# A change to a kernel

A Trainium2 kernel in raw Bass. Each change is traced through the code before it is run; then its result is given, and at the end why.

## The inputs

From the reference program:

~~~python
D_MODEL = 1024
BATCH = 1
SEQ = 512
DEPTH = 1
CHUNK = 64
LEFT_CHUNKS = 8
HEAD_DIM = 64
N_HEADS_A = 8
N_HEADS_B = 8
WIDTH_A = N_HEADS_A * HEAD_DIM
WIDTH_B = N_HEADS_B * HEAD_DIM
MAX_REL = 128
N_REL = 2 * MAX_REL + 1
QUERY_BLOCK = 128
D_FF = 2816
CONV_WIDTH = 3
IN_WIDTH = 3 * WIDTH_A + 3 * WIDTH_B + 2 * D_MODEL
EPS = 1e-6
PLE_DIM = 256
HG_HEADS = 4
HG_DK = 128
HG_DV = 128
HG_KW = HG_HEADS * HG_DK
HG_VW = HG_HEADS * HG_DV
HG_CHUNK = 64
FOX_HEADS = 8
FOX_DH = 64
FOX_W = FOX_HEADS * FOX_DH
FOX_BLOCK = 128
D_FF_2 = ((-(-8 * D_MODEL // 3) + 255) // 256) * 256
OFF_HG_Q = 0
OFF_HG_F = OFF_HG_Q + HG_KW
OFF_HG_I = OFF_HG_F + HG_KW
OFF_HG_G = OFF_HG_I + HG_VW
OFF_FOX_Q = OFF_HG_G + HG_VW
OFF_FOX_K = OFF_FOX_Q + FOX_W
OFF_FOX_V = OFF_FOX_K + FOX_W
OFF_FOX_F = OFF_FOX_V + FOX_W
OFF_GATE = OFF_FOX_F + FOX_HEADS
IN_COLS = OFF_GATE + 2 * D_MODEL
_drawn_inputs = setup_inputs
def setup_inputs(seed=0):
    out = dict(first_inputs(seed))
    for name, value in second_inputs(seed + 1).items():
        if name != "x":
            out[name + "_2"] = value
    return out
def setup_inputs(seed=0):
    import zlib
    import numpy as np
    out = dict(_drawn_inputs(seed))
    spreads = {}
    factors = {'norm1_g': 5.031,
     'q_norm_g': 8.0,
     'k_norm_g': 8.0,
     'rel_bias': 4.553,
     'norm2_g': 3.615,
     'ffn_conv_b': 7.32,
     'norm_mix_g_2': 6.45,
     'hg_lb_logits_2': 8.0,
     'hg_onorm_g_2': 8.0,
     'fox_q_norm_g_2': 21.637,
     'fox_k_norm_g_2': 8.0,
     'norm_ffn_g_2': 18.077,
     'norm_ple_g_2': 64.0,
     'p_2': 2.67,
     'w_ple_gate_2': 3.974,
     'w_ple_proj_2': 2.673}
    for name, (base, spread) in spreads.items():
        noise = np.random.default_rng([zlib.crc32(name.encode()), seed]).standard_normal(out[name].shape)
        drawn = base * np.exp(spread * noise) if base else spread * noise
        out[name] = __import__('jax').numpy.asarray(drawn.astype(out[name].dtype))
    for name, factor in factors.items():
        out[name] = (out[name] * factor).astype(out[name].dtype)
    return out
~~~

## The kernel

This version passes the check below. Parts that the changes do not touch are left out, as marked.

~~~python
import concourse.bass as bass
from concourse import mybir
from contextlib import ExitStack
F32 = mybir.dt.float32
F32R = mybir.dt.float32r
U32 = mybir.dt.uint32
ALU = mybir.AluOpType
ACT = mybir.ActivationFunctionType
AX = mybir.AxisListType
P = 128
S = 512
TB = S // P
D = 1024
DC = D // P
FF = 2816
FC = FF // P
NH = 8
HD = 64
HH = 4
CH = 64
NREL = 257
EPS = 1e-6
NEG = -1e30
SPLIT_SLOTS = 8
RAW_SLOTS = 4
LEVELS = (32, 16, 8, 4, 2, 1)
PAIRS = NH // 2
STEPS = TB * PAIRS
ADDED = 6
LAG = 2
class Phase:
    def __init__(self, name, kc, groups):
        self.name, self.kc, self.groups = name, kc, groups
PHASES = [Phase(*a) for a in (
    ("qB", 8, 1), ("kB", 8, 1), ("vB", 8, 1), ("qA", 8, 1), ("kA", 8, 1), ("vA", 8, 1),
    ("gateB", 8, 2), ("branchB", 4, 2), ("gateA", 8, 2), ("branchA", 4, 2), ("out1", 8, 2),
    ("up1", 8, 11), ("down1", 22, 2),
    ("hf", 8, 1), ("hq", 8, 1), ("hi", 8, 1), ("hg", 8, 1), ("fq", 8, 1), ("fk", 8, 1), ("fv", 8, 1),
    ("gateH", 8, 2), ("branchH", 4, 2), ("gateF", 8, 2), ("branchF", 4, 2), ("out2", 8, 2),
    ("up2", 8, 11), ("down2", 22, 2), ("pproj", 2, 2), ("pgate", 8, 2))]
PH = {}
_slot = _group = 0
for _p in PHASES:
    _p.slot0, _p.group0 = _slot, _group
    _slot += _p.kc * _p.groups
    _group += _p.groups
    PH[_p.name] = _p
SLOTS = _slot
OWNER = {name: "adad" for name in ("qB", "kB", "vB", "qA", "kA", "vA", "hi", "fq", "fk", "fv")}
OWNER |= {name: "aaaa" for name in ("gateB", "gateA", "gateH", "gateF", "pgate", "hq", "hf", "hg")}
OWNER |= {name: "dddd" for name in ("branchB", "branchA", "branchH", "branchF", "out1", "out2",
                                    "down1", "down2", "up1")}
OWNER["up2"] = "aadd"
OWNER["pproj"] = "adad"
def taken_before(name, g, who):
    total = 0
    for p in PHASES:
        per = OWNER[p.name].count(who)
        if p.name == name:
            return g * per + total if per else total
        total += per * p.groups
    raise KeyError(name)
def previous_group(name, g):
    if g:
        return name, g - 1
    i = PHASES.index(PH[name])
    return (PHASES[i - 1].name, PHASES[i - 1].groups - 1) if i else None
def first_bank(name, g):
    return 4 if (name, g) in (("down1", 0), ("down2", 0), ("pproj", 1)) else 0
def by_tile(name, g):
    return 4 if name in ("out1", "out2", "down1", "down2", "pgate") and g == 1 else 1
def make_schedule():
    s = []
    def run(names, plan=(), fill=True):
        behind = {}
        for at, step in plan:
            behind.setdefault(at, []).append(step)
        n = 0
        for name in names:
            name, _, only = name.partition(":")
            p = PH[name]
            for g in range(p.groups) if not only else [int(only)]:
                for k in range(p.kc):
                    s.append(("slot", name, g, k))
                    if fill and k < p.kc - by_tile(name, g):
                        s.append(("fill", name, g, k))
                    if k == p.kc - 1 and (by_tile(name, g) == 1 or name == "pgate"):
                        s.append(("take", name, g, 0, 4))
                        if fill:
                            s.append(("fill", name, g, k))
                    s.extend(behind.pop(n, ()))
                    n += 1
        assert not behind, behind
    def attention(kind, first, last):
        room = [min(i, STEPS - 1) % TB + 3 for i in range(STEPS + LAG + 1)]
        return [(first + sum(room[:i]) * (last - first + 1) // sum(room), ("att", kind, i))
                for i in range(len(room))]
    def head_norms(q, k, first, first_k):
        tiles = [(at + n, x, n) for x, at in ((q, first), (k, first_k)) for n in range(4)]
        return sorted([(at + 2, ("scale", x, n)) for at, x, n in tiles]
                      + [(at, ("square", x, n)) for at, x, n in tiles], key=lambda x: x[0])
    def residual(name, norm, plan=(), meanwhile=None):
        run([name + ":0"])
        run([name + ":1"], [(1 + j // 2, (what, norm, j)) for j in range(4) for what in ("x_square", "x_add")]
            + list(plan))
        s.extend([("take", name, 1, 0, 1), ("x_square", norm, 4),
                  ("take", name, 1, 1, 2), ("x_square", norm, 5), ("x_add", norm, 4),
                  ("take", name, 1, 2, 3), ("x_square", norm, 6), ("x_add", norm, 5),
                  ("take", name, 1, 3, 4), ("sumsq", norm, 0), ("x_square", norm, 7),
                  ("sumsq", norm, 6), ("sumsq", norm, 7)] + [("warm", norm)] * (meanwhile is None))
        fills = [("fill", name, 1, k) for k in range(PH[name].kc - by_tile(name, 1), PH[name].kc)]
        s.append(("norm", norm, 0))
        if meanwhile:
            run([meanwhile], fill=False)
            name, _, g = meanwhile.partition(":")
            fills += [("fill", name, int(g), k) for k in range(PH[name].kc)]
        s.extend([*fills[:2], ("norm", norm, 1), *fills[2:]])
    s.append(("start",))
    s.extend([("sumsq", 0, 0), ("vec", 0), ("warm", 0), ("norm", 0, 0), ("prefill", 4), ("prefill", 5),
              ("norm", 0, 1), ("prefill", 6), ("prefill", 7)])
    run(["qB", "kB", "vB", "qA", "kA", "vA", "gateB", "branchB", "gateA"],
        [(16, ("vec", 1))] + attention("B", 19, 47) + head_norms("qA", "kA", 49, 53) + attention("A", 59, 85))
    run(["branchA"])
    residual("out1", 1)
    s.append(("up", "up1"))
    residual("down1", 2, [(4, ("foxw",))])
    levels = []
    for x in range(7):
        levels.append((2 + 3 * x, ("hg_mm", x)))
        if x < 5:
            levels.append((2 + 3 * x, ("hg_prep", x + 1)))
        levels.append((2 + 3 * x, ("hg_merge", x)))
# ... lines 133 to 148 left out
SCHEDULE = make_schedule()
def transposed(i):
    if not 0 <= i < STEPS:
        return ()
    return (1,) if i % TB < 2 else (0, 1)
def transposed_before(i, unit):
    return sum(len(transposed(j)) for j in range(i)) + transposed(i).index(unit)
def finished_pair(i):
    j = i - LAG - TB
    return j // TB if j >= 0 and j % TB == 0 and j // TB < PAIRS else None
def bank_uses():
    use, count = {}, [0] * 8
    def take(key, bank):
        use[key] = (bank, count[bank])
        count[bank] += 1
# ... lines 164 to 167 left out
        elif x[0] in ("vec", "warm"):
# ... lines 169 to 210 left out
USE = bank_uses()
def square_indices():
    index, n = {}, 0
    for x in SCHEDULE:
        if x[0] == "x_square" and x[2] > 0:
            n += 1
            index[("x_add" if x[2] < ADDED else "sumsq", *x[1:])] = n
        elif x[0] == "square":
            n += 1
            index[("scale", *x[1:])] = n
    return index
SQUARE = square_indices()
CONSUMER = {n: step for step, n in SQUARE.items()}
SUMMED = [step for step in SQUARE if step[0] != "x_add"]
def two_block_kernel(nc, a, out):
    ctx = ExitStack()
    with ctx:
        KB = 1024
        base = nc.sbuf_base
        base += -base % (2 * KB)
        at = [base]
        def place(name, shape, dt=F32, offset=None):
            n = 4
            for d in shape[1:]:
                n *= d
            if offset is None:
                offset = at[0]
                at[0] += n + (-n % 64)
            return nc.alloc_sbuf_tensor_at(name, shape, dt, offset=offset)
        xT = place("xT", [P, DC, S])
        h_hi = place("h_hi", [P, DC, S], F32R)
        h_lo = place("h_lo", [P, DC, S], F32R)
# ... lines 243 to 252 left out
        vec = place("vec", [P, 53 + 176])
# ... lines 254 to 268 left out
        U = at[0] + (-at[0] % (2 * KB))
        assert U + 112 * KB <= nc.sbuf_usable_end, (U, nc.sbuf_usable_end)
        def u(name, kb, shape, dt=F32):
            return place(name, shape, dt, offset=U + kb * KB)
        work = [u(f"work{i}", 96 + 2 * i, [P, S]) for i in range(8)]
        sq_ring = [work[6], work[7]]
        sq_sum = work[4]
        xtok = u("xtok", 0, [P, TB, D])
        x_squares = u("x_squares", 48, [P, TB, D])
        vrows = u("vrows", 16, [P, 3, P])
        rb = u("rb", 58, [NH, NREL])
        rb_ext = u("rb_ext", 60, [NH, 640])
        qk1 = {"qB": u("qB", 0, [P, 4, S]), "kB": u("kB", 8, [P, 4, S]), "qA": u("qA", 24, [P, 4, S]),
               "kA": u("kA", 32, [P, 4, S]), "fq": u("fq", 72, [P, 4, S]), "fk": u("fk", 80, [P, 4, S])}
        vtok = {"vB": u("vB", 16, [P, 4, S]), "vA": u("vA", 40, [P, 4, S]),
                "fv": u("fv", 88, [P, 4, S]), "hi": u("hv", 24, [P, 4, S])}
        bias_mask = u("bias_mask", 48, [P, NH, S])
        yB = (u("yB_hi", 64, [P, 4, S], F32R), u("yB_lo", 72, [P, 4, S], F32R))
        yA = (u("yA_hi", 80, [P, 4, S], F32R), u("yA_lo", 88, [P, 4, S], F32R))
        keep = [u(f"keep{i}", 80 + 2 * i, [P, S]) for i in range(2)]
        after = [u(f"after{i}", 84 + 2 * i, [P, S]) for i in range(2)]
        sig_halves = {"gateB": (0, 8), "gateA": (64, 72), "gateH": (56, 64), "gateF": (48, 16), "pgate": (16, 24)}
        sig = {name: [u(f"{name}{i}", kb, [P, 4, S]) for i, kb in enumerate(v)] for name, v in sig_halves.items()}
        probs_t = {}
        for kind, kb in (("B", 88), ("A", 16), ("F", 40)):
            apart, skip = (104 - kb) // 2, (96 - kb) // 2
            both = u(f"probs_t{kind}", 112 - 4 * apart, [P, 2, apart, S])
            probs_t[kind] = both[:, :, skip:skip + TB, :]
        g_hi = u("g_hi", 0, [P, FC, S], F32R)
        g_lo = u("g_lo", 44, [P, FC, S], F32R)
        acc = u("acc", 88, [P, 4, S])
        hq = u("hq", 0, [P, HH, S])
        hk = u("hk", 8, [P, HH, S])
        hb = u("hb", 16, [P, HH, S])
# ... lines 303 to 319 left out
        ps = [ctx.enter_context(nc.psum_tensor(f"bank{i}", [P, S], F32)) for i in range(8)]
        bias_dram = nc.dram_tensor("bias_ext", (NH, 640), F32, kind="Internal").ap()
        c_dram = nc.dram_tensor("c_neg", (NH, S), F32, kind="Internal").ap()
        def sem(name):
            return ctx.enter_context(nc.semaphore(name))
# ... lines 325 to 340 left out
        x_ready = sem("x_ready")
# ... lines 342 to 345 left out
        hf_ready, hhi_ready = sem("hf_ready"), sem("hhi_ready")
        hlo_ready = [sem("hlo_even"), sem("hlo_odd")]
        qkrs_ready = sem("qkrs_ready")
        qk_ready = {n: sem(f"{n}_ready") for n in ("qA", "kA", "fq", "fk")}
        A = {kind: {n: sem(f"{n}{kind}") for n in (
            "sc_done", "s_ready", "e_ready", "r_ready", "p_ready", "tr_done", "pv_done", "yhi", "ylo")}
            for kind in "BAF"}
        A["B"] |= {n: sem(f"{n}B") for n in ("keep_ready", "beta_ready", "after_ready")}
        mix_ready, mixhi_ready, mixlo_ready = sem("mix_ready"), sem("mixhi_ready"), sem("mixlo_ready")
# ... lines 355 to 364 left out
        out_ready, out_full = sem("out_ready"), sem("out_full")
        def gate(name, j):
            return sig[name][j // 4][:, j % 4, :]
        def of_level(lev, t):
            if lev == 6:
                return t
            m = LEVELS[lev]
            return t.rearrange("p (n w) -> p n w", w=2 * m)[:, :, m:]
        def in_query_order(name, n, bank):
            if name != "qA":
                return qk1[name][:, n, :], bank
            return (qk1[name][:, n, :].rearrange("p (b t) -> p b t", t=P)[:, :, ::-1],
                    bank.rearrange("p (b t) -> p b t", t=P))
        def x_out(e, odd, copy):
            for j in (4 + odd, odd, 2 + odd, 6 + odd):
                e.wait_ge(xt_done, j + 1)
                copy(xT[:, j, :], ps[j][:, :])
                if j >= 4:
                    e.nop().then_inc(bank_free[j], 1)
        def h_rest(e, norm, j):
            e.wait_ge(hhi_ready, norm * DC + j + 1)
            e.tensor_tensor(h_lo[:, j, :], work[j % 2][:, :], h_hi[:, j, :].bitcast(F32), ALU.subtract).then_inc(hlo_ready[j % 2], 1)
        def h_done(e, norm, j):
            e.wait_ge(hlo_ready[j % 2], (norm * DC + j) // 2 + 1)
        def kinds(kind):
            return {"B": ("qB", "kB", "vB", yB), "A": ("qA", "kA", "vA", yA), "F": ("fq", "fk", "fv", yF)}[kind]
        def slots_used(e, name, g, k):
            p = PH[name]
            if k == p.kc - 1:
                e.wait_ge(tile_done, (g + (p.group0 + 1)) * 4)
            else:
                before = p.slot0 - p.group0
                e.wait_ge(slot_used, g * (p.kc - 1) + (before + k + 1))
        def tile_ready(e, name, g, n):
            e.wait_ge(tile_done, g * 4 + (PH[name].group0 * 4 + n + 1))
        def tile_taken(e, name, g, n):
            who = OWNER[name][n]
            e.wait_ge(taken[who], taken_before(name, g, who) + (OWNER[name][:n + 1].count(who)))
        def bank_wait(e, key):
            b, n = USE[key]
            if n:
                e.wait_ge(bank_free[b], n)
            return ps[b]
# ... lines 408 to 432 left out
        def _(e):
# ... lines 434 to 436 left out
            def small_loads():
# ... lines 438 to 440 left out
                for i, n in enumerate(("q_norm_g", "k_norm_g", "fox_q_norm_g_2", "fox_k_norm_g_2")):
                    yield e.dma_start(vrows[40 + i:41 + i, 0, :].rearrange("a (t c) -> a t c", t=2),
                                a[n][:, None, :].to_broadcast([1, 2, HD])).then_inc(vec_full, 16)
                yield e.dma_start(vrows[44:45, 0, :], a["hg_onorm_g_2"]).then_inc(vec_full, 16)
                yield e.dma_start(vrows[45:53, 0, :], a["hg_lb_logits_2"].rearrange("a (r c) -> (a r) c", c=P)).then_inc(vec_full, 16)
# ... lines 446 to 455 left out
            def load(name, g, k, s):
                pos = (PH[name].slot0 + (g * PH[name].kc if isinstance(g, int) else 0) + k)
                if not (isinstance(g, int) and pos < RAW_SLOTS):
                    e.wait_ge(hi_full, s - (RAW_SLOTS - 1))
                    e.wait_ge(lo_full, s - (RAW_SLOTS - 1))
                pos %= RAW_SLOTS
                parts = source(name, k, g)
                for cols, src in parts:
                    dst = w_raw[:, pos, cols]
                    if name == "up1":
                        dst = dst.rearrange("p (t c) -> p t c", t=2)
                    e.dma_start(dst, src).then_inc(raw_full[pos], 32 // len(parts))
            for i, p in enumerate(PHASES):
                if p.name in ("up1", "up2"):
                    with e.Fori(0, p.groups) as g:
                        for k in range(p.kc):
                            load(p.name, g, k, g * p.kc + (p.slot0 + k))
                else:
                    for g in range(p.groups):
                        for k in range(p.kc):
                            load(p.name, g, k, p.slot0 + g * p.kc + k)
                            if p.name == "kB" or p.name == "vB" or (p.name == "qB" and k >= RAW_SLOTS):
                                next(small, None)
                if p.name == "qA":
                    e.wait_ge(rb_ready, 1)
                    e.dma_start(bias_dram, rb_ext[:, :]).then_inc(scratch_full, 16)
                    e.wait_ge(scratch_full, 16)
                    e.dma_start(bias_mask[:, :, :], bass.AP(bias_dram.tensor, 0, [[1, P], [640, NH], [1, S]])).then_inc(bias_full, 16)
                if p.name == "up2":
                    h_done(e, 3, DC - 2)
                    h_done(e, 3, DC - 1)
                    e.dma_start(ptok[:, :, :], a["p_2"][0, 0].rearrange("(t p) c -> p t c", p=P)).then_inc(p_full, 16)
            for j in range(8):
# ... lines 489 to 493 left out
        def _(e):
            seq = [0]
            def link(ins):
                seq[0] += 1
                ins.then_inc(pool_seq, 1)
                e.wait_ge(pool_seq, seq[0])
            def lo(pos, s):
                e.wait_ge(hi_full, s + 1)
                e.tensor_tensor(w_lo[:, pos % SPLIT_SLOTS, :], w_raw[:, pos % RAW_SLOTS, :],
                                w_hi[:, pos % SPLIT_SLOTS, :].bitcast(F32), ALU.subtract).then_inc(lo_full, 1)
# ... lines 504 to 525 left out
            for x in SCHEDULE:
# ... lines 527 to 544 left out
                elif x[0] == "att" and x[1] == "B" and x[2] < STEPS:
                    n = (x[2] % TB + 1) * P
                    for i in (2 * x[2], 2 * x[2] + 1):
                        e.wait_ge(A["B"]["beta_ready"], i + 1)
                        e.wait_ge(A["B"]["after_ready"], i + 1)
                        w = work[i % 4]
                        e.tensor_tensor(w[:, 0:n], w[:, 0:n], after[i % 2][:, 0:n], ALU.mult).then_inc(A["B"]["p_ready"], 1)
                elif x[0] == "hg_decay":
                    e.wait_ge(x_ready, 3 * DC)
# ... lines 554 to 562 left out
        def tokens_of(t, kind):
            v = t.rearrange("p (b t) -> p b t", t=P)
            return v[:, :, ::-1] if kind == "A" else v
        def ring_free(e, kind, i):
            if i >= LAG:
                e.wait_ge(A[kind]["tr_done"], transposed_before(i - LAG, transposed(i - LAG)[-1]) + 1)
        def transposes_out(e, kind, i, unit, copy):
            a_, c = A[kind], i % TB + 1
# ... lines 571 to 573 left out
            if pair:
                e.wait_ge(a_["pv_done"], pair)
            if c <= 2:
                o = probs_t[kind][:, :, 0:c, q]
# ... lines 578 to 581 left out
        def att_act(e, kind, i):
            a_ = A[kind]
            n = (i % TB + 1) * P
            if i < STEPS and kind == "B":
                ring_free(e, kind, i)
                for h in range(2):
# ... lines 588 to 590 left out
                    if i:
                        e.wait_ge(a_["after_ready"], j - 1)
                    e.activation(keep[h][:, 0:n], ps[b][:, 0:n], ACT.Sigmoid, scale=-1.0).then_inc(a_["keep_ready"], 1)
                    e.activation(work[j % 4][:, 0:n], ps[b][:, 0:n], ACT.Sigmoid).then_inc(a_["beta_ready"], 1)
                    e.wait_ge(a_["beta_ready"], j + 1)
# ... lines 596 to 606 left out
            if pair is not None:
                e.wait_ge(a_["pv_done"], pair + 1)
                b, use = USE[("out", kind, pair)]
                y = kinds(kind)[3]
                e.activation(tokens_of(y[0][:, pair, :], kind), ps[b][:, :].rearrange("p (b t) -> p b t", t=P),
                             ACT.Copy).then_inc(a_["yhi"], 1)
            if i < STEPS and kind != "B":
                k = 0 if kind == "A" else 1
                e.wait_ge(a_["r_ready"], i + 1)
                for j in (2 * i, 2 * i + 1):
                    ring = work[j % 4][:, 0:n]
                    e.activation(ring, ring, ACT.Copy, scale=rinv[:, k, j:j + 1]).then_inc(a_["p_ready"], 1)
        def conv_col(tap, tile, half):
            return bass.ds(tile + (53 + 44 * tap + FC * half), 1) if not isinstance(tile, int) else \
                slice(53 + 44 * tap + FC * half + tile, 54 + 44 * tap + FC * half + tile)
        def up_act(e, name, hi):
            p, q = PH[name], up_sem[name]
            def group(g, u_):
# ... lines 625 to 629 left out
                if name == "up1":
                    for n in range(4):
# ... lines 632 to 634 left out
                        e.activation(acc[:, n, :], ps[banks + n][:, :], ACT.Identity,
                                     bias=vec[:, conv_col(3, g * 2 + n % 2, n // 2)],
                                     scale=vec[:, conv_col(2, g * 2 + n % 2, n // 2)]).then_inc(q["first"], 1)
                    for n in range(2):
                        e.wait_ge(taken["d"], taken_before(name, g, "d") + n + 1)
# ... lines 640 to 646 left out
                for n in range(2):
                    e.wait_ge(q["prod"], g * 2 + n + 1)
                    dst = g_hi[:, bass.ds(g * 2 + n, 1), :].rearrange("p a t -> p (a t)")
                    e.wait_ge(const_ready, 2)
                    e.activation(dst, acc[:, n, :], ACT.Copy).then_inc(q["hi"], 1)
            up_groups(e, p, group)
        def up_groups(e, p, group):
            group(0, 0)
            group(1, 1)
            with e.Fori(1, p.groups // 2) as it:
                group(it * 2, 0)
                group(it * 2 + 1, 1)
            group(p.groups - 1, 0)
        @block.scalar
        def _(e):
            seq = [0]
            def link(ins):
                seq[0] += 1
                ins.then_inc(act_seq, 1)
                e.wait_ge(act_seq, seq[0])
            def hi(pos, s, name=None, g=None, k=None):
                r = pos % RAW_SLOTS
                e.wait_ge(raw_full[r], (s - pos) * (32 // RAW_SLOTS) + 32 * (pos // RAW_SLOTS + 1))
                if name:
                    slots_used(e, name, g, k)
                e.activation(w_hi[:, pos % SPLIT_SLOTS, :], w_raw[:, r, :], ACT.Copy).then_inc(hi_full, 1)
            table = [None]
            def uses(name):
                if table[0] != name:
                    e.preload_act_table_set(name + "_and_others")
                table[0] = name
            sq_n = [0]
            def squares_used(n):
                step = CONSUMER[n]
                if step[0] == "x_add":
                    e.wait_ge(added, step[2] + ADDED * (step[1] - 1) + 1)
                else:
                    e.wait_ge(sq_used, SUMMED.index(step) + 1)
            def square(src):
                n = sq_n[0]
                sq_n[0] += 1
                if n >= 2:
                    squares_used(n - 1)
                e.activation(sq_ring[n % 2][:, :], src, ACT.Square).then_inc(sq_ready, 1)
            for x in SCHEDULE:
# ... lines 692 to 715 left out
                elif what == "norm":
# ... lines 717 to 725 left out
                    for j in range(4 * x[2], 4 * x[2] + 4):
                        e.wait_ge(hf_ready, x[1] * DC + j + 1)
                        e.activation(h_hi[:, j, :], work[j % 2][:, :], ACT.Copy).then_inc(hhi_ready, 1)
                elif what == "take":
                    _, name, g, first, end = x
# ... lines 731 to 734 left out
                    for n in range(first, end):
# ... lines 736 to 739 left out
                        if name in ("qB", "kB", "qA", "kA", "fq", "fk"):
                            o, i_ = in_query_order(name, n, bank)
                            e.activation(o, i_, ACT.Copy, scale=HD ** -0.5 if name == "qB" else 1.0).then_inc(taken["a"], 1)
                        elif name in vtok:
                            e.activation(vtok[name][:, n, :], bank, ACT.Copy).then_inc(taken["a"], 1)
                        elif name in sig:
                            e.activation(gate(name, 4 * g + n), bank, ACT.Sigmoid).then_inc(taken["a"], 1)
                        elif name in ("hq", "hg"):
                            dst = hq if name == "hq" else hgate
                            e.activation(dst[:, n, :], bank, ACT.Silu).then_inc(taken["a"], 1)
                        elif name == "hf":
                            e.activation(hk[:, n, :], bank, ACT.Sigmoid).then_inc(taken["a"], 1)
                        elif name == "pproj":
                            link(e.activation(pproj[:, 4 * g + n, :], bank, ACT.Copy))
                            e.nop().then_inc(taken["a"], 1)
                            if first_bank(name, g) == 4:
                                e.nop().then_inc(bank_free[4 + n], 1)
                    if name in ("branchA", "branchF"):
                        for n in range(4):
                            j = 4 * g + n
                            e.wait_ge(mix_ready, (DC if name == "branchF" else 0) + j + 1)
                            e.activation(h_hi[:, j, :], gate("gateA" if name == "branchA" else "gateF", j), ACT.Copy).then_inc(mixhi_ready, 1)
                elif what == "square":
                    if x[1:] == ("qA", 0):
                        e.wait_ge(A["B"]["pv_done"], PAIRS)
                    tile_taken(e, x[1], 0, x[2])
                    square(qk1[x[1]][:, x[2], :])
                elif what == "scale":
                    _, name, n = x
                    uses("natural_log_exp")
                    b, use = USE[x]
                    count = {"qA": 0, "kA": 4, "fq": 8, "fk": 12}[name] + n
                    t = work[4 + n % 2]
                    if count >= 2:
# ... lines 774 to 785 left out
                elif what == "foxw":
                    e.wait_ge(small_full, 32)
                    e.activation(wf_hi[:, :, :], wf_raw[:, :, :], ACT.Copy).then_inc(ff["w_hi"], 1)
                elif x == ("foxf", 1):
                    uses("natural_log_exp")
# ... lines 791 to 818 left out
                elif what == "hg_kt":
                    for h in range(HH):
                        e.wait_ge(hgs["kt_done"], h + 1)
                        b, use = USE[("kt", h)]
                        e.activation(hKt[:, h, :], ps[b][:, :], ACT.Copy).then_inc(bank_free[b], 1)
                elif what == "hg_out":
                    if x[1] < TB:
# ... lines 826 to 835 left out
                    if x[1] > 0:
                        pr = x[1] - 1
                        e.wait_ge(hgs["y"], pr + 1)
                        e.activation(yH[0][:, :, pr * P:(pr + 1) * P], work[2 + pr % 2][:, :].rearrange("p (h t) -> p h t", h=HH),
                                     ACT.Copy).then_inc(hgs["yhi"], 1)
                elif what == "pT":
                    for c in range(2):
                        b, use = USE[("pT", c)]
                        e.wait_ge(p_done, c + 1)
                        e.activation(pT_hi[:, c, :], ps[b][:, :], ACT.Copy).then_inc(p_hi, 1)
        def take_dve(e, name, g, first, end, link):
            if name == "pgate":
                for n in range(4):
                    j = 4 * g + n
                    tile_taken(e, "pgate", g, n)
                    tile_taken(e, "pproj", g, n)
                    e.wait_ge(xback_ready, j + 1)
                    link(e.tensor_tensor(otok[:, j, :], pproj[:, j, :], gate("pgate", j), ALU.mult))
                    e.tensor_tensor(otok[:, j, :], otok[:, j, :], xback[:, j, :], ALU.add).then_inc(out_ready, 1)
                return
            for n in range(first, end):
# ... lines 857 to 863 left out
                    e.tensor_scalar(o, i_, HD ** -0.5 if name == "qB" else 1.0, None,
                                    ALU.mult).then_inc(taken["d"], 1)
                elif name in vtok:
                    e.tensor_copy(vtok[name][:, n, :], ps[n][:, :]).then_inc(taken["d"], 1)
                elif name == "pproj":
                    link(e.tensor_copy(pproj[:, j, :], bank))
                    e.nop().then_inc(taken["d"], 1)
                    if first_bank(name, g) == 4:
                        e.nop().then_inc(bank_free[4 + n], 1)
                elif name in ("branchB", "branchH"):
                    t = gate("gate" + name[-1], j)
                    tile_taken(e, "gate" + name[-1], g, n)
                    e.tensor_tensor(t, ps[n][:, :], t, ALU.mult).then_inc(taken["d"], 1)
                elif name in ("branchA", "branchF"):
                    first, second = ("gateB", "gateA") if name == "branchA" else ("gateH", "gateF")
                    t = gate(second, j)
                    tile_taken(e, second, g, n)
                    e.tensor_tensor(t, ps[n][:, :], t, ALU.mult).then_inc(taken["d"], 1)
                    e.wait_ge(taken["d"], taken_before(name, g, "d") + n + 1)
                    e.tensor_tensor(t, t, gate(first, j), ALU.add).then_inc(mix_ready, 1)
                elif name in ("out1", "out2", "down1", "down2"):
                    k = {"out1": 1, "down1": 2, "out2": 3, "down2": 4}[name]
                    e.tensor_tensor(xT[:, j, :], bank, xT[:, j, :], ALU.add).then_inc(x_ready, 1)
                    e.wait_ge(x_ready, k * DC + j + 1)
                    e.nop().then_inc(taken["d"], 1)
                    if first_bank(name, g) == 4:
                        e.nop().then_inc(bank_free[4 + n], 1)
            if name in ("branchA", "branchF"):
                for n in range(4):
                    j = 4 * g + n
                    e.wait_ge(mixhi_ready, (DC if name == "branchF" else 0) + j + 1)
                    e.tensor_tensor(h_lo[:, j, :], gate("gateA" if name == "branchA" else "gateF", j),
                                    h_hi[:, j, :].bitcast(F32), ALU.subtract).then_inc(mixlo_ready, 1)
        def att_dve(e, kind, i, link):
            a_ = A[kind]
            n = (i % TB + 1) * P
            if i < STEPS:
                if kind != "B":
                    ring_free(e, kind, i)
                for h in range(2):
                    j = 2 * i + h
                    head = 2 * (i // TB) + h
                    ring = work[j % 4]
                    b, use = USE[("sc", kind, j)]
                    e.wait_ge(a_["sc_done"], j + 1)
                    if kind == "B":
                        d = ps[b][:, n - P:n]
                        e.tensor_tensor(d, d, strict[:, :], ALU.add).then_inc(a_["s_ready"], 1)
                    elif kind == "A":
                        if j == 0:
                            e.wait_ge(bias_full, 16)
                            link(e.tensor_scalar(bias_mask[64:128, :, S - 64:S], bias_mask[64:128, :, S - 64:S], NEG, None, ALU.add))
                        link(e.tensor_tensor_reduce(out=ring[:, 0:n], in0=ps[b][:, 0:n], in1=bias_mask[:, head, S - n:S],
                                                    scale=-1.0, scalar=3e38, op0=ALU.add, op1=ALU.min,
                                                    accum_out=mneg[:, 0, j:j + 1]))
                        e.nop().then_inc(bank_free[b], 1)
                        e.nop().then_inc(a_["s_ready"], 1)
                    else:
                        if j == 0:
                            e.wait_ge(ff["rows"], 16)
                        d = ps[b][:, n - P:n]
                        link(e.tensor_tensor(d, d, causal[:, :], ALU.add))
                        link(e.scalar_tensor_tensor(out=ring[:, 0:n], in0=ps[b][:, 0:n], scalar=ctok[:, i % TB, head:head + 1],
                                                    in1=c_rows[:, head, 0:n], op0=ALU.add, op1=ALU.add))
                        e.nop().then_inc(bank_free[b], 1)
                        e.tensor_reduce(mneg[:, 1, j:j + 1], ring[:, 0:n], axis=AX.X, op=ALU.max, negate=True).then_inc(a_["s_ready"], 1)
            for unit in transposed(i - LAG):
                if kind == "A" or unit == 0 or len(transposed(i - LAG)) == 1:
                    transposes_out(e, kind, i - LAG, unit, lambda o, s: e.tensor_copy(o, s))
            if i < STEPS and kind == "B":
                for h in range(2):
                    j = 2 * i + h
                    e.wait_ge(a_["keep_ready"], j + 1)
                    if i:
                        e.wait_ge(a_["p_ready"], j - 1)
                    k_, o_ = keep[h], after[h]
                    link(e.memset(o_[:, n - 1:n], 1.0))
                    rev = lambda t, lo_, hi_: t[:, hi_ - 1:(lo_ - 1 if lo_ else None):-1]
                    e.tensor_tensor_scan(rev(o_, 0, n - 1), rev(k_, 1, n), rev(k_, 1, n), 1.0,
                                         ALU.mult, ALU.bypass).then_inc(a_["after_ready"], 1)
            elif i < STEPS:
                k = 0 if kind == "A" else 1
                e.wait_ge(a_["e_ready"], 2 * i + 2)
                e.reciprocal(rinv[:, k, 2 * i:2 * i + 2], rsum[:, k, 2 * i:2 * i + 2]).then_inc(a_["r_ready"], 1)
            pair = finished_pair(i)
            if pair is not None:
                e.wait_ge(a_["yhi"], pair + 1)
                b, use = USE[("out", kind, pair)]
                y = kinds(kind)[3]
                link(e.tensor_tensor(tokens_of(y[1][:, pair, :], kind), ps[b][:, :].rearrange("p (b t) -> p b t", t=P),
                                     tokens_of(y[0][:, pair, :], kind).bitcast(F32), ALU.subtract))
                e.nop().then_inc(bank_free[b], 1)
                e.nop().then_inc(a_["ylo"], 1)
        def up_dve(e, name):
            p, q = PH[name], up_sem[name]
            def group(g, u_):
                banks = 4 * u_
                if name == "up1":
                    for n in range(4):
                        col = g * 2 + n % 2
                        e.wait_ge(q["first"], g * 4 + n + 1)
                        for shift, tap, s_ in ((1, 1, q["conv1"]), (2, 0, taken["d"])):
                            if shift == 2:
# ... lines 967 to 997 left out
                tile_taken(e, "hf", 0, 3)
# ... lines 999 to 1092 left out
        def _(e):
            seq = [0]
            def link(ins):
                seq[0] += 1
                ins.then_inc(dve_seq, 1)
                e.wait_ge(dve_seq, seq[0])
            for x in SCHEDULE:
# ... lines 1100 to 1116 left out
                elif what == "vec":
# ... lines 1118 to 1132 left out
                    e.tensor_tensor(lb[:, 1, :], vec[:, 45:49], lb[:, 0, :], ALU.subtract)
                    e.tensor_tensor(lb[:, 2, :], vec[:, 49:53], lb[:, 0, :], ALU.subtract).then_inc(hgs["lb"], 1)
                elif what == "norm":
                    if x[2] == 0:
                        e.wait_ge(rstd_ready, x[1] + 1)
                    gain = 8 * x[1]
                    def scaled(j):
                        if j >= 2:
                            h_done(e, x[1], j - 2)
                        e.scalar_tensor_tensor(out=work[j % 2][:, :], in0=xT[:, j, :], scalar=vec[:, gain + j:gain + j + 1],
                                               in1=work[2][:, :], op0=ALU.mult, op1=ALU.mult).then_inc(hf_ready, 1)
# ... lines 1144 to 1170 left out
                elif x == ("foxf", 1):
# ... lines 1172 to 1176 left out
                    e.scalar_tensor_tensor(out=fx[:, 1, :], in0=fx[:, 0, :], scalar=-1.0, in1=fx[:, 0, :],
                                           op0=ALU.mult, op1=ALU.min).then_inc(ff["x"], 1)
                    e.wait_ge(ff["l"], 1)
                    link(e.scalar_tensor_tensor(out=fx[:, 1, :], in0=fx[:, 0, :], scalar=0.0, in1=fx[:, 1, :],
                                                op0=ALU.min, op1=ALU.subtract))
                    link(e.tensor_tensor_scan(fx[:, 2, :], fx[:, 1, :], fx[:, 1, :], 0.0, ALU.add, ALU.bypass))
                    e.tensor_scalar(cT[:, :], fx[:, 2, :], -1.0, None, ALU.mult).then_inc(ff["c"], 1)
                elif x == ("foxf", 2):
                    e.wait_ge(ff["ct"], 1)
# ... lines 1186 to 1204 left out
        def att_pe(e, kind, i):
# ... lines 1206 to 1224 left out
            if pair is not None:
# ... lines 1226 to 1233 left out
                for c in range(TB):
                    for h in range(2):
                        d = slice((2 * pair + h) * HD, (2 * pair + h + 1) * HD)
                        mm = e.matmul(bank[64 * h:64 * h + 64, c * P:S], vtok[vn][:, c, d], probs_t[kind][:, h, c, c * P:S],
                                      start=c == 0, stop=c == TB - 1, skip_group_check=True)
                mm.then_inc(a_["pv_done"], 1)
            j = i - LAG
            for unit in transposed(j):
# ... lines 1242 to 1251 left out
        def _(e):
            def operand(name, k):
                if name.startswith("branch"):
                    y = {"B": yB, "A": yA, "H": yH, "F": yF}[name[-1]]
                    return y[0][:, k, :], y[1][:, k, :]
                if name.startswith("down"):
                    return g_hi[:, k, :], g_lo[:, k, :]
                if name == "pproj":
                    return pT_hi[:, k, :], pT_lo[:, k, :]
                return h_hi[:, k, :], h_lo[:, k, :]
            norm_of = {"qB": 0, "kB": 0, "vB": 0, "qA": 0, "kA": 0, "vA": 0, "gateB": 0, "gateA": 0,
                       "up1": 1, "hq": 2, "hf": 2, "hi": 2, "hg": 2, "fq": 2, "fk": 2, "fv": 2,
                       "gateH": 2, "gateF": 2, "up2": 3, "pgate": 4}
            def activations_ready(name, g, k):
                first = isinstance(g, int) and g == 0
                if not first:
                    return
                if name in norm_of and name in ("qB", "up1", "hf", "up2", "pgate"):
                    h_done(e, norm_of[name], k)
                elif name in ("out1", "out2"):
                    e.wait_ge(mixlo_ready, (DC if name == "out2" else 0) + k + 1)
                elif name.startswith("down") and k % 2 == 0:
                    e.wait_ge(up_sem["up" + name[-1]]["lo"], k + 2)
                elif name == "branchH" and k == 0:
                    e.wait_ge(hgs["ylo"], TB)
                elif name.startswith("branch") and name != "branchH":
                    e.wait_ge(A[name[-1]]["ylo"], k + 1)
                elif name == "pproj" and k == 0:
                    e.wait_ge(p_lo, 1)
            def tile_products(name, g, k, banks, n):
                p = PH[name]
                pos = (p.slot0 + (g * p.kc if isinstance(g, int) else 0) + k) % SPLIT_SLOTS
                x_hi, x_lo = operand(name, k)
                c = slice(n * P, (n + 1) * P)
                if name in ("vB", "vA", "fv", "hi", "pproj", "pgate"):
                    ops = [(x_hi[:, c], w_lo[:, pos, :]), (x_lo[:, c], w_hi[:, pos, :]), (x_hi[:, c], w_hi[:, pos, :])]
                else:
                    ops = [(w_lo[:, pos, c], x_hi), (w_hi[:, pos, c], x_lo), (w_hi[:, pos, c], x_hi)]
                for i, (l, r) in enumerate(ops):
                    mm = e.matmul(ps[banks + n][:, :], l, r, start=k == 0 and i == 0, stop=k == p.kc - 1 and i == 2)
                return mm
# ... lines 1293 to 1363 left out
                    def group(g, u_):
                        def check(n):
                            if isinstance(g, int) and g == 0:
                                tile_taken(e, *previous_group(name, 0), n)
                            elif isinstance(g, int) and g == 1:
                                b, use = USE[(name, 4 + n)]
                                e.wait_ge(bank_free[b], use)
                            else:
                                tile_taken(e, name, g - 2, n)
                        for k in range(p.kc):
                            slot(name, g, k, 4 * u_, check)
# ... lines 1375 to 1462 left out
_INS = ['x', 'norm1_g', 'w_in', 'q_norm_g', 'k_norm_g', 'rel_bias', 'w_branch_a', 'w_branch_b', 'w_out',
# ... lines 1464 to 1467 left out
def kernel(**inputs):
# ... lines 1469 to 1473 left out
    for name in _INS:
        v = np.ascontiguousarray(inputs[name])
        arrays[f"in_{name}"] = v
        aps[name] = nc.dram_tensor(f"in_{name}", v.shape, mybir.dt.from_np(v.dtype), kind="ExternalInput").ap()
    out = nc.dram_tensor("out_x", (1, S, D), F32, kind="ExternalOutput").ap()
# ... lines 1479 to 1482 left out
~~~

## The check

Each version is built for the chip and then run in the instruction-level simulator with its race detector on. The run must end, and the outputs must be finite and agree with the reference within bounds. A version can fail by a data race, a semaphore race, a deadlock, NaN or inf, wrong values, a read of memory that it has not written, or a refusal by the build. The simulator fills memory that was never written with NaN and refuses most reads of bytes that still belong to an earlier tile. The race detector takes semaphore waits and drains, with what follows from them, as order. Queue order serves between TensorE's matmuls and transposes, except in the row-tile case below; on another engine it does not order a compute instruction's write after an earlier compute instruction's read, whatever the distance. It also counts as data races, when nothing orders them, two engines on one PSUM bank and 32-partition quadrant, reads included; two matmuls from different row tiles of one tiling mode into one bank and quadrant; and two Pool instructions in which different Q7 cores both read or both write the same 16 partitions, the cores being counted from each operand's start partition. A wait on an engine's compute instruction covers its earlier compute instructions. Most reads of SBUF or PSUM bytes last written under another tensor's name are refused, padding included.

## Change 1, to the kernel above

~~~diff
--- before.py
+++ after.py
@@ -32,8 +32,8 @@
     def __init__(self, name, kc, groups):
         self.name, self.kc, self.groups = name, kc, groups
 PHASES = [Phase(*a) for a in (
-    ("qB", 8, 1), ("kB", 8, 1), ("vB", 8, 1), ("qA", 8, 1), ("kA", 8, 1), ("vA", 8, 1),
-    ("gateB", 8, 2), ("branchB", 4, 2), ("gateA", 8, 2), ("branchA", 4, 2), ("out1", 8, 2),
+    ("qA", 8, 1), ("kA", 8, 1), ("vA", 8, 1), ("qB", 8, 1), ("kB", 8, 1), ("vB", 8, 1),
+    ("gateA", 8, 2), ("branchA", 4, 2), ("gateB", 8, 2), ("branchB", 4, 2), ("out1", 8, 2),
     ("up1", 8, 11), ("down1", 22, 2),
     ("hf", 8, 1), ("hq", 8, 1), ("hi", 8, 1), ("hg", 8, 1), ("fq", 8, 1), ("fk", 8, 1), ("fv", 8, 1),
     ("gateH", 8, 2), ("branchH", 4, 2), ("gateF", 8, 2), ("branchF", 4, 2), ("out2", 8, 2),
@@ -48,7 +48,7 @@
 SLOTS = _slot
 OWNER = {name: "adad" for name in ("qB", "kB", "vB", "qA", "kA", "vA", "hi", "fq", "fk", "fv")}
 OWNER |= {name: "aaaa" for name in ("gateB", "gateA", "gateH", "gateF", "pgate", "hq", "hf", "hg")}
-OWNER |= {name: "dddd" for name in ("branchB", "branchA", "branchH", "branchF", "out1", "out2",
+OWNER |= {name: "dddd" for name in ("branchA", "branchB", "branchH", "branchF", "out1", "out2",
                                     "down1", "down2", "up1")}
 OWNER["up2"] = "aadd"
 OWNER["pproj"] = "adad"
@@ -92,7 +92,7 @@
                     n += 1
         assert not behind, behind
     def attention(kind, first, last):
-        room = [min(i, STEPS - 1) % TB + 3 for i in range(STEPS + LAG + 1)]
+        room = [min(i, STEPS - 1) % TB + 5 for i in range(STEPS + LAG + 1)]
         return [(first + sum(room[:i]) * (last - first + 1) // sum(room), ("att", kind, i))
                 for i in range(len(room))]
     def head_norms(q, k, first, first_k):
@@ -118,9 +118,9 @@
     s.append(("start",))
     s.extend([("sumsq", 0, 0), ("vec", 0), ("warm", 0), ("norm", 0, 0), ("prefill", 4), ("prefill", 5),
               ("norm", 0, 1), ("prefill", 6), ("prefill", 7)])
-    run(["qB", "kB", "vB", "qA", "kA", "vA", "gateB", "branchB", "gateA"],
-        [(16, ("vec", 1))] + attention("B", 19, 47) + head_norms("qA", "kA", 49, 53) + attention("A", 59, 85))
-    run(["branchA"])
+    run(["qA", "kA", "vA", "qB", "kB", "vB", "gateA", "branchA", "gateB"],
+        [(8, ("vec", 1))] + head_norms("qA", "kA", 9, 17) + attention("A", 24, 52) + attention("B", 53, 85))
+    run(["branchB"])
     residual("out1", 1)
     s.append(("up", "up1"))
     residual("down1", 2, [(4, ("foxw",))])
@@ -278,19 +278,19 @@
         vrows = u("vrows", 16, [P, 3, P])
         rb = u("rb", 58, [NH, NREL])
         rb_ext = u("rb_ext", 60, [NH, 640])
-        qk1 = {"qB": u("qB", 0, [P, 4, S]), "kB": u("kB", 8, [P, 4, S]), "qA": u("qA", 24, [P, 4, S]),
-               "kA": u("kA", 32, [P, 4, S]), "fq": u("fq", 72, [P, 4, S]), "fk": u("fk", 80, [P, 4, S])}
-        vtok = {"vB": u("vB", 16, [P, 4, S]), "vA": u("vA", 40, [P, 4, S]),
+        qk1 = {"qA": u("qA", 0, [P, 4, S]), "kA": u("kA", 8, [P, 4, S]), "qB": u("qB", 24, [P, 4, S]),
+               "kB": u("kB", 32, [P, 4, S]), "fq": u("fq", 72, [P, 4, S]), "fk": u("fk", 80, [P, 4, S])}
+        vtok = {"vA": u("vA", 16, [P, 4, S]), "vB": u("vB", 40, [P, 4, S]),
                 "fv": u("fv", 88, [P, 4, S]), "hi": u("hv", 24, [P, 4, S])}
         bias_mask = u("bias_mask", 48, [P, NH, S])
-        yB = (u("yB_hi", 64, [P, 4, S], F32R), u("yB_lo", 72, [P, 4, S], F32R))
-        yA = (u("yA_hi", 80, [P, 4, S], F32R), u("yA_lo", 88, [P, 4, S], F32R))
-        keep = [u(f"keep{i}", 80 + 2 * i, [P, S]) for i in range(2)]
-        after = [u(f"after{i}", 84 + 2 * i, [P, S]) for i in range(2)]
-        sig_halves = {"gateB": (0, 8), "gateA": (64, 72), "gateH": (56, 64), "gateF": (48, 16), "pgate": (16, 24)}
+        yA = (u("yA_hi", 64, [P, 4, S], F32R), u("yA_lo", 72, [P, 4, S], F32R))
+        yB = (u("yB_hi", 80, [P, 4, S], F32R), u("yB_lo", 88, [P, 4, S], F32R))
+        keep = [u(f"keep{i}", 48 + 2 * i, [P, S]) for i in range(2)]
+        after = [u(f"after{i}", 52 + 2 * i, [P, S]) for i in range(2)]
+        sig_halves = {"gateA": (0, 8), "gateB": (64, 72), "gateH": (56, 64), "gateF": (48, 16), "pgate": (16, 24)}
         sig = {name: [u(f"{name}{i}", kb, [P, 4, S]) for i, kb in enumerate(v)] for name, v in sig_halves.items()}
         probs_t = {}
-        for kind, kb in (("B", 88), ("A", 16), ("F", 40)):
+        for kind, kb in (("A", 88), ("B", 16), ("F", 40)):
             apart, skip = (104 - kb) // 2, (96 - kb) // 2
             both = u(f"probs_t{kind}", 112 - 4 * apart, [P, 2, apart, S])
             probs_t[kind] = both[:, :, skip:skip + TB, :]
@@ -474,9 +474,10 @@
                     for g in range(p.groups):
                         for k in range(p.kc):
                             load(p.name, g, k, p.slot0 + g * p.kc + k)
-                            if p.name == "kB" or p.name == "vB" or (p.name == "qB" and k >= RAW_SLOTS):
-                                next(small, None)
-                if p.name == "qA":
+                            if p.name == "qA" and k >= RAW_SLOTS:
+                                for _ in range(5):
+                                    next(small, None)
+                if p.name == "vA":
                     e.wait_ge(rb_ready, 1)
                     e.dma_start(bias_dram, rb_ext[:, :]).then_inc(scratch_full, 16)
                     e.wait_ge(scratch_full, 16)
@@ -754,14 +755,12 @@
                             e.nop().then_inc(taken["a"], 1)
                             if first_bank(name, g) == 4:
                                 e.nop().then_inc(bank_free[4 + n], 1)
-                    if name in ("branchA", "branchF"):
+                    if name in ("branchB", "branchF"):
                         for n in range(4):
                             j = 4 * g + n
                             e.wait_ge(mix_ready, (DC if name == "branchF" else 0) + j + 1)
-                            e.activation(h_hi[:, j, :], gate("gateA" if name == "branchA" else "gateF", j), ACT.Copy).then_inc(mixhi_ready, 1)
+                            e.activation(h_hi[:, j, :], gate("gateB" if name == "branchB" else "gateF", j), ACT.Copy).then_inc(mixhi_ready, 1)
                 elif what == "square":
-                    if x[1:] == ("qA", 0):
-                        e.wait_ge(A["B"]["pv_done"], PAIRS)
                     tile_taken(e, x[1], 0, x[2])
                     square(qk1[x[1]][:, x[2], :])
                 elif what == "scale":
@@ -870,12 +869,12 @@
                     e.nop().then_inc(taken["d"], 1)
                     if first_bank(name, g) == 4:
                         e.nop().then_inc(bank_free[4 + n], 1)
-                elif name in ("branchB", "branchH"):
+                elif name in ("branchA", "branchH"):
                     t = gate("gate" + name[-1], j)
                     tile_taken(e, "gate" + name[-1], g, n)
                     e.tensor_tensor(t, ps[n][:, :], t, ALU.mult).then_inc(taken["d"], 1)
-                elif name in ("branchA", "branchF"):
-                    first, second = ("gateB", "gateA") if name == "branchA" else ("gateH", "gateF")
+                elif name in ("branchB", "branchF"):
+                    first, second = ("gateA", "gateB") if name == "branchB" else ("gateH", "gateF")
                     t = gate(second, j)
                     tile_taken(e, second, g, n)
                     e.tensor_tensor(t, ps[n][:, :], t, ALU.mult).then_inc(taken["d"], 1)
@@ -888,11 +887,11 @@
                     e.nop().then_inc(taken["d"], 1)
                     if first_bank(name, g) == 4:
                         e.nop().then_inc(bank_free[4 + n], 1)
-            if name in ("branchA", "branchF"):
+            if name in ("branchB", "branchF"):
                 for n in range(4):
                     j = 4 * g + n
                     e.wait_ge(mixhi_ready, (DC if name == "branchF" else 0) + j + 1)
-                    e.tensor_tensor(h_lo[:, j, :], gate("gateA" if name == "branchA" else "gateF", j),
+                    e.tensor_tensor(h_lo[:, j, :], gate("gateB" if name == "branchB" else "gateF", j),
                                     h_hi[:, j, :].bitcast(F32), ALU.subtract).then_inc(mixlo_ready, 1)
         def att_dve(e, kind, i, link):
             a_ = A[kind]
~~~

### Trace

1. Hunks in order.
- `PHASES`: the A and B projections, gates and branches swap places. `slot0`, `group0`, `taken_before` and `previous_group` derive from the list.
- `OWNER`: key order only.
- `attention`: `room` adds 5 where it added 3, for kinds A, B and F.
- `run`: `("vec", 1)` goes to slot 8, head norms to 9 and 17, attention A to 24–52 and attention B to 53–85; `branchB` comes last.
- Buffers: qA/kA/vA at 0/8/16 KiB, qB/kB/vB at 24/32/40, yA at 64, yB at 80, `keep` at 48, `after` at 52; gate halves and the `probs_t` bases swap.
- Loader: up to five small loads per slot at qA k=4..7; the bias DMA comes after vA.
- ACT: mix copies follow `branchB`; the `pv_done` wait before the first square goes.
- DVE: multiply and mix roles swap between `branchA` and `branchB`.

2. Schedule positions. The slots are qA 0–7, kA 8–15, vA 16–23, qB 24–31, kB 32–39, vB 40–47, gateA 48–63, branchA 64–71, gateB 72–87. `take qA` falls at 7 and `take kA` at 15. Squares of qA fall at 9–12 and scales at 11–14; squares of kA fall at 17–20 and scales at 19–22. Attention A opens at 24. `room` is 5,6,7,8 four times plus three 8s, 128 in all, so step 18 of A lies at 24 + 120·29//128 = 51. Step 18 of B lies at 53 + 120·33//128 = 83. The last plan position, 83, is below 88 slots, so `assert not behind` holds.

3. Does `keep`/`after` inside `bias_mask` race? `bias_mask` covers 48–64 KiB, one head per 2 KiB; `keep` takes heads 0–1 and `after` heads 2–3. DVE reads the mask in A's `tensor_tensor_reduce`, each inside `link`, whose `e.wait_ge(dve_seq, seq[0])` completes it. `after` is first written by the DVE `memset` in B step 0, behind those waits. `keep` is written by ACT; the lines just before that write are left out, but its input is the score bank that DVE masks with `.then_inc(a_["s_ready"], 1)`. A wait on that instruction covers DVE's earlier mask reads. The scan fills 0..n-2 and the memset n-1, so Pool's read of 0:n finds `after`'s own bytes.

4. Does `probs_t` collide? For A, `apart` = 8 and `skip` = 4: half 0 is 88–96, half 1 is 104–112. For B, `apart` = 44 and `skip` = 40: half 0 is 16–24 (vA's old bytes), half 1 again 104–112. B's first transposes follow A's last PV matmul (position 51) in the PE queue. A copy out of PSUM takes results of those transposes, and completion on PE follows program order, as the Trainium skill's TensorE page states. So vA and `probs_tA` have been read. The head step is 22528 elements, inside the 16-bit field that the SBUF page gives. yB_lo at 88–96 overwrites `probs_tA` only at B's first finished pair, later still.

5. Is the removed wait needed? It guarded `sq_ring` (work[6], work[7]) against B's PV reads of 104–112. B now runs after the head norms, so those reads do not yet exist. `tile_taken(e, x[1], 0, x[2])` remains. A's copies into 104–112 follow `qk_ready`, scores and transposes, hence follow the scales that read the ring. After B, `x_square` of out1 lies behind the out1 products, which come after B's PV on PE.

6. Does work[0..3] pass safely from A to B? `ring_free` skips steps 0 and 1. B's first ACT write there follows a score matmul at 53; A's last transposes are at step 17, before 51, so PE order covers them. Norm 0's use of work[0..2] is closed for A by PE's `h_done` before the qA products.

7. Gates. gateA group 0 lands on qA (0–8) at position 55 and group 1 on kA at 63. ACT waits for `tile_done` of products issued after A's scores. gateB lands on yA (64–80) at 79 and 87, after branchA's products at 64–71. The DVE mix reads `gateA` in 0–16 and `gateB` in 64–80, both intact, and both consumers name `gateB`. branchA's `ylo` waits (64–67) follow 51; branchB's follow 83. No circle appears.

8. Values. `in_query_order` still keys on qA, and the `HD ** -0.5` scale on qB. The new offsets carry their own names, so the arithmetic per head is unchanged.

9. Small loads. Before: 4 + 8 + 8 = 20 calls of `next(small, None)`. Now: 4·5 = 20. The vrows bytes (16–17.5) are rewritten by `take vA` at 23; `("vec", 1)` at 8 transposes them first on PE, and `tile_done` covers it.

10. Are the small loads too early? A kB load (s=8) waited for `hi_full` ≥ 5, which `prefill 4` gives after the first norm half. At qA k=7 the wait is only `hi_full` ≥ 4. `rb` at 58–59 KiB lies in `x_squares` (48–64), so a load of `rb` at k=4..7 could meet the squares of x. Likewise more `vec_full` increments could be in flight at `("vec", 0)`. The place of `rb` in the list, any wait inside `small_loads` and the start step are left out. The printed lines show an order lost for this pair but not whether another one closes it, so this remains a risk and not a finding.

11. Bias DMA. After vA's loads SP waits for `rb_ready`. The vA loads need `hi_full` up to 21, from fills that run ahead of PE, and `vec 1` at 8 needs none of the qB slots that are held back. `scratch_full` closes the read of `rb_ext` before `bias_mask` overwrites it. DVE's first A step waits for `bias_full`.

12. Is the q gain ready at scale 11? The `vec 1` step feeds `vec[:, 45:49]` to the next DVE operations and stands ahead of the scales. The lines that apply the gain are left out. Nothing printed contradicts the order.

13. `room` for F moves its steps by at most one slot; banks and counts come from `SCHEDULE`. `bank_uses` is partly left out.

14. Weighing. Every visible reuse closes by PE order or a named semaphore. The riskiest new access is ACT's write of `keep` over `bias_mask`, closed by `.then_inc(a_["s_ready"], 1)` behind the linked mask reads. The remaining doubt is the early small loads against `x_squares`, which would be a data race. The forecast is a pass.

Verdict before the run: it passes the check (chance of passing: 64 in 100).

### Result

The version failed with a data race.

~~~text
RaceCondition: Single-core race (core 0)
WRITE(h_hi_50) without proper synchronization with prior op READ(h_hi_50) which is PE instruction #48, but this WRITE is only synchronized with PE instructions through #34.
Prior Instruction I-7742 :  PE Matmult wait:S[x_ready]>=8 out=[dt.float32@bank2_set:[[512, 128], [1, 512]]] in=[dt.float32r@h_hi_50_set:[[4096, 128], [1, 512]], dt.float32r@w_lo_54_set+256:[[4096, 128], [1, 128]]] start_tensor_calc=True stop_tensor_calc=False tile_size=(128, 128) tile_position=(0, 0) 
Current Instruction I-2405 : ACT Activation wait:S[hf_ready]>=1 out=[dt.float32r@h_hi_50_set:[[4096, 128], [1, 512]]] in=[dt.float32@work0_78_set:[[512, 128], [1, 512]], 0, 1, 0] func=ActivationFunctionType.Copy  update:S[hhi_ready]++1
~~~

## Trying a fix

The message sets a PE read of `h_hi` (PE instruction #48, stationary `w_lo` at +256, output bank2) before ACT's write of `h_hi`. That write waits for `hf_ready` >= 1, so it is the copy for norm 0, tile 0, and it is ordered only after PE #34. The read fits qA, k=0, n=2, the first product of that tile. `activations_ready` calls `h_done` only for "qB", "up1", "hf", "up2" and "pgate". The change puts qA first in `PHASES` and in `run`, so its products start with no wait for norm 0, against step 6. The repair must give that wait to qA; the later norm 0 phases follow in PE order. The same slip stands in the loader: sixteen calls of `next(small, None)` moved before `hi_full` >= 5, so `rb` can meet `x_squares`. They go to kA, two per slot.

~~~diff
--- before.py
+++ after.py
@@ -475,6 +475,6 @@
                         for k in range(p.kc):
                             load(p.name, g, k, p.slot0 + g * p.kc + k)
-                            if p.name == "qA" and k >= RAW_SLOTS:
-                                for _ in range(5):
+                            if p.name == "kA" or (p.name == "qA" and k >= RAW_SLOTS):
+                                for _ in range(2 if p.name == "kA" else 1):
                                     next(small, None)
                 if p.name == "vA":
@@ -1266,5 +1266,5 @@
                 if not first:
                     return
-                if name in norm_of and name in ("qB", "up1", "hf", "up2", "pgate"):
+                if name in norm_of and name in ("qA", "up1", "hf", "up2", "pgate"):
                     h_done(e, norm_of[name], k)
                 elif name in ("out1", "out2"):
~~~

Each k of qA now waits for `hlo_ready`, behind both halves of norm 0, so the read follows the write. The loader makes 4 + 16 = 20 calls; the last falls at s=15 and needs `hi_full` and `lo_full` >= 12, which the fills behind qA k=0..3 give before `("vec", 1)`, so no circle forms. The first four loads keep their early place. Left-out lines tied to the old phase order remain the main risk; a pass is likelier. Chance of passing: 77 in 100.

The patched version passed the check.

The pass confirms the tuple hunk, which cures the fault; the patched version was not run on a chip. The loader hunk guesses at left-out lines, adds order that no message asked for, gives up part of the early loads, and no run tested it alone. "The same slip" and "so `rb` can meet `x_squares`" say more than the printed lines show: the loader names its new phases in the diff, and whether another order keeps `rb` off the squares is left out. "behind both halves of norm 0" is false of each k: k=0 waits only for `hlo_ready[0]` >= 1, that is, tile 0.

## Why change 1 failed

The rule is that the first consumer of a buffer on another engine must be ordered after its producer, by its own wait or by an earlier one that implies it; later instructions in that engine's queue are then behind the same wait. It comes from the code and the message; the Trainium skill's overview agrees that engines run in parallel and synchronise only through semaphores. Before the change qB was both listed and first. On a chip PE could multiply by unwritten or stale `h_hi`, giving wrong values; not run.

The trace in hindsight. Step 6 is false where it says "Norm 0's use of work[0..2] is closed for A by PE's `h_done` before the qA products." It took the wait to move with the phase, while the diff has no hunk in `activations_ready`. Reading that tuple against the new first phase gives the failure directly. The `ylo` waits of step 7 take their kind from the phase's own name, so they moved with the phases; the `h_done` wait is tied to a list of first phases, and no step checks that list against the new order.

Step 14's "Every visible reuse closes by PE order or a named semaphore" falls with it. The doubt of step 10, early small loads against `x_squares`, is not what the message reports; the patched version moved sixteen calls for those loads, so its pass neither confirms nor clears that doubt. Step 9's 20 calls, and the sums of step 2 (128 in all, positions 51 and 83), recount correctly. Step 11's `hi_full` "up to 21" does not: the last vA load is s = 23, and `s - (RAW_SLOTS - 1)` gives 20; nothing in the result turns on it.

To carry over. When a change reorders phases, search the unchanged code for conditions that name the old first phase, and check that the new first consumer of each buffer is still ordered after its producer, by its own wait or by an earlier one.
